# A change to a kernel

A Trainium2 kernel in raw Bass. Each change is traced through the code before it is run; then its result is given, and at the end why.

## The inputs

From the reference program:

~~~python
D_MODEL = 1024
BATCH = 1
SEQ = 256
DEPTH = 2
N_A_LAYERS = DEPTH // 2
N_B_LAYERS = DEPTH - N_A_LAYERS
PLE_DIM = 256
SSM_DIM = D_MODEL
SSM_GROUP_DIM = 16
SSM_GROUPS = SSM_DIM // SSM_GROUP_DIM
SSM_STATE = 64
SSM_CHUNK = 128
N_HEADS = 8
HEAD_DIM = 64
Q_BLOCK = 128
REL_BUCKETS = 32
REL_MAX_EXACT = REL_BUCKETS // 2
REL_MAX_DIST = 128
D_FF = 2816
CONV_WIDTH = 3
NEG_INF = -1e30
EPS = 1e-6
A_HEADS = 8
A_KV_HEADS = 2
A_WIDTH = A_HEADS * HEAD_DIM
A_KV_WIDTH = A_KV_HEADS * HEAD_DIM
IDX_HEADS = 4
IDX_DIM = 64
IDX_SCALE = (IDX_HEADS * IDX_DIM) ** -0.5
TOPK_MAX = 256
POOL_WINDOWS = (2, 4, 8, 16)
POOL_GROUP = 128
POOL_WIDTH = POOL_GROUP * len(POOL_WINDOWS)
EVEN_MIX_WIDTH = A_WIDTH + POOL_WIDTH
EVEN_IN_COLS = A_WIDTH + 2 * A_KV_WIDTH + IDX_HEADS * IDX_DIM + IDX_DIM + IDX_HEADS + POOL_WIDTH
C_HEADS = 16
C_WIDTH = C_HEADS * HEAD_DIM
D_FF_2 = -(-8 * D_MODEL // (3 * 256)) * 256
N_EVEN = (DEPTH + 1) // 2
N_ODD = DEPTH // 2
def setup_inputs(seed=0):
    out = dict(first_inputs(seed))
    for name, value in second_inputs(seed + 1).items():
        if name != "x":
            out[name + "_2"] = value
    return out
def setup_inputs(seed=0):
    import zlib
    import numpy as np
    out = dict(_drawn_inputs(seed))
    spreads = {}
    factors = {'ssm_norm': 3.835,
     'ssm_lambda_re': 8.0,
     'lambda_q1': 3.418,
     'lambda_k1': 4.62,
     'lambda_q2': 2.94,
     'lambda_k2': 4.326,
     'ple_norm': 3.691,
     'ev_q_norm_g_2': 8.0,
     'ev_k_norm_g_2': 8.0}
    for name, (base, spread) in spreads.items():
        noise = np.random.default_rng([zlib.crc32(name.encode()), seed]).standard_normal(out[name].shape)
        drawn = base * np.exp(spread * noise) if base else spread * noise
        out[name] = __import__('jax').numpy.asarray(drawn.astype(out[name].dtype))
    for name, factor in factors.items():
        out[name] = (out[name] * factor).astype(out[name].dtype)
    return out
~~~

## The kernel

This version passes the check below. Parts that the changes do not touch are left out, as marked.

~~~python
import math
from contextlib import ExitStack
import numpy as np
import concourse.bass as bass
from concourse import mybir
P = 128
D = 1024
T = 256
KT = D // P
TT = T // P
FF = 2816
STEPS = FF // (2 * P)
# ... lines 13 to 23 left out
RING = 6
SPLIT = 3
# ... lines 26 to 28 left out
START, BANK, N_SLOTS, _u = {}, {}, 0, 0
for _name, _n in STAGES:
    START[_name], BANK[_name] = N_SLOTS, _u
# ... lines 32 to 48 left out
class Count:
    def __init__(self, sem):
        self.sem, self.n, self.i, self.per = sem, 0, None, 0
    def value(self):
        return self.n if self.i is None else self.i * self.per + self.n
# ... lines 54 to 58 left out
class Counts:
    def __init__(self, eng, sems):
        self.eng, self.sems, self.c = eng, sems, {}
    def of(self, name):
        if name not in self.c:
            self.c[name] = Count(self.sems(name))
        return self.c[name]
    def up(self, ins, name):
        c = self.of(name)
        c.n += 1
        ins.then_inc(c.sem, 1)
    def up_and_wait(self, ins, name):
        self.up(ins, name)
        self.eng.wait_ge(self.of(name).sem, self.of(name).value())
# ... lines 73 to 76 left out
    def wait(self, name, k=1):
        c = self.of(name)
        c.n += k
        self.eng.wait_ge(c.sem, c.value())
# ... lines 81 to 87 left out
def program(nc, a, out):
# ... lines 89 to 91 left out
    with ctx:
        def sb(name, shape, dt=f32):
            return ctx.enter_context(nc.sbuf_tensor(name, shape, dt))
        ring = sb("ring", [P, RING, 2048])
        w_hi = sb("w_hi", [P, SPLIT, 2048], f32r)
        w_lo = sb("w_lo", [P, SPLIT, 2048], f32r)
        x = sb("x", [P, KT, T])
        sq = sb("sq", [P, KT, T])
        par = sb("par", [P, N_COLS])
        rstd = sb("rstd", [P, T])
        tok = sb("tok", [P, 4])
# ... lines 103 to 109 left out
        acc = ctx.enter_context(nc.psum_tensor("acc", [P, 4, 512], f32))
        up = [ctx.enter_context(nc.psum_tensor(f"up{i}", [P, 2, T], f32)) for i in range(2)]
        aux = [ctx.enter_context(nc.psum_tensor(f"aux{i}", [P, 512], f32)) for i in range(2)]
        eps, neg_lam, sub_g, lam_e = little[:, 0:1], little[:, 1:2], little[:, 2:3], little[:, 3:5]
        def pcol(name, lo=0, n=None):
            s, e = COLS[name]
            return par[:, s + lo:(s + lo + n) if n else e]
        ident, ones = pcol("ident"), pcol("ones")
        def gain(name, m):
            return pcol("gain", GAIN[name] * KT + m, 1)
        sems = {}
        def sem(name):
            if name not in sems:
                sems[name] = ctx.enter_context(nc.semaphore(name))
            return sems[name]
        ring_full = [sem(f"ring_full{i}") for i in range(RING)]
        DMAS = ["par", "x", "s5_par", "s5_mat", "s5_c", "s5_t", "pe0", "pe1", "bias_oh", "bias_w",
                "bias_r", "causal", "stickmask", "outd"]
        dma = {n: sem(f"dma_{n}") for n in DMAS}
# ... lines 129 to 141 left out
        (s_cs, s_sn, s_p, s_c, s_b, s_y, s_tmat, s_prep, s_mag, s_phi, s_e, s_t, s_init) = carve(
            (PAIRS, P), (PAIRS, P), (2, 2, 2 * T), (2, PAIRS, 32), (2, KT, P), (2, T), (P,), (3, PAIRS), (PAIRS,),
            (PAIRS,), (3, PAIRS), (2, 2, 2), (2, 2))
# ... lines 145 to 151 left out
        (d_k, d_q, d_v, d_bias, d_tmp, d_sq, d_l, d_a, d_at, d_st) = carve(
            (KT, T), (KT, T), (TT, D), (HEADS, T), (3, 2 * T), (2, 2 * T), (2, 2 * T), (2, T),
            (2, 2 * T), (64,))
        d_oh = mix[0:33, 0:384 + HEADS]
        (e_v, e_k, e_q, e_pl, e_tmp, e_sq, e_l, e_a, e_at, e_mask, e_causal, e_w, e_rel, e_st, e_m8,
         e_out, e_pa, e_cnt, e_pw) = carve(
            (TT, P), (T,), (4, T), (7, T), (3, 2 * T), (2, 2 * T), (2, 2 * T), (2, 2 * T), (4, 2 * T),
            (2, T), (2, T), (TT, 4), (T,), (64,), (8,), (2, T), (4, 16 + T), (4, T), (4, P))
# ... lines 160 to 165 stand in the diff
            return v.rearrange("p e (c t) -> p e c t", c=2)
        def local(table, n, k):
            return table[:, 2 * n:2 * n + 2].unsqueeze(2).broadcast_to([P, 2, k, P])
        def hi(name):
            return opnd[SET[name]][:, 0]
        def lo(name):
            return opnd[SET[name]][:, 1]
        block = ctx.enter_context(nc.Block())
        @block.sync
        def _(sp):
            def load(r, slot):
                sp.dma_start(ring[:, r], a["stream"][slot].rearrange("a p n -> (a p) n")).then_inc(ring_full[r], 16)
            sp.dma_start(par[:], a["par"]).then_inc(dma["par"], 16)
            sp.dma_start(x[:], a["x"]).then_inc(dma["x"], 16)
# ... lines 180 to 182 left out
            with sp.Fori(0, turns) as i:
                for r in range(RING):
                    sp.wait_ge(sem("w_ready"), i * RING + (r + 1))
                    load(r, bass.ds(i * RING + (RING + r), 1))
            for s in range(RING * (turns + 1), N_SLOTS):
                sp.wait_ge(sem("w_ready"), s - RING + 1)
                load(s % RING, slice(s, s + 1))
            c = Counts(sp, sem)
            for m in range(KT):
                c.wait("x_ready", 8 * 9 + 1 if m == 0 else 1)
                sp.dma_start(out[m], x[:, m]).then_inc(dma["outd"], 16)
            sp.wait_ge(dma["outd"], 16 * KT)
        @block.gpsimd
        def _(pool):
            c = Counts(pool, sem)
            def low_part(s, k=0):
                c.wait("w_hi_ready")
# ... lines 200 to 206 stand in the diff
                c.wait("s5_prod", 2)
                c.up(nc.gpsimd.tensor_tensor(m[:, :, 1], r[:, :, 0], m[:, :, 1], ALU.subtract), "s5_sum")
                c.up(nc.gpsimd.tensor_tensor(m[:, :, 0], m[:, :, 0], r[:, :, 1], ALU.add), "s5_sum")
# ... lines 210 to 214 left out
                c.up(nc.gpsimd.tensor_tensor(by_chunk(s_p[:, 0]), local(s_cs, n, 4), by_chunk(z), ALU.mult),
                     "s5_out_pool")
# ... lines 217 to 226 stand in the diff
                c.enter(i, w_hi_ready=RING, w_ready=RING)
                for k in range(RING):
                    low_part(first, k)
                c.leave(turns)
            for s in range(first + turns * RING, N_SLOTS):
                low_part(s)
        @block.scalar
        def _(act):
# ... lines 235 to 237 left out
            def high_part(s, i=None):
                dyn = 0 if i is None else i
                act.wait_ge(ring_full[s % RING], dyn * 16 + 16 * (s // RING + 1))
                if s >= SPLIT:
                    act.wait_ge(sem("mm_done"), dyn * RING + (s - SPLIT + 1))
                c.up(A(w_hi[:, s % SPLIT], ring[:, s % RING], ACT.Copy), "w_hi_ready")
            def high_parts_to(s):
                while ahead[0] <= min(s, N_SLOTS - 1):
                    high_part(ahead[0])
                    ahead[0] += 1
            def new_operand(name, squares=True):
                for m in range(KT):
                    if squares:
                        c.up(A(sq[:, m], x[:, m], ACT.Square), "sq_ready")
                    c.up(A(hi(name)[:, m], x[:, m], ACT.Copy, scale=gain(name, m)), "hi_ready")
            def from_psum(name, m, src, buf, scale=1.0):
                b = buf[:, m % 2]
                if m >= 2:
# ... lines 256 to 266 stand in the diff
            w = s_work
            c.up(A(w[:, 0], s_prep[:, 2], ACT.Exp), "dt")
            c.wait("s5_mu")
# ... lines 270 to 288 stand in the diff
                c.up_and_wait(A(s_cs[:, q], s_sn[:, q], ACT.Sin, scale=TWO_PI / 2), "s5_sin")
# ... lines 290 to 303 stand in the diff
            def operand_tile(name, m):
                c.wait("x_ready")
                c.up(A(sq[:, m], x[:, m], ACT.Square), "sq_ready")
                c.up(A(hi(name)[:, m], x[:, m], ACT.Copy, scale=gain(name, m)), "hi_ready")
            for m in range(KT):
                s = START["glu"] + m
                high_parts_to(s + 2)
                act.wait_ge(sem("mm_done"), s + 1)
# ... lines 312 to 344 left out
            def pe_operand(l):
                act.wait_ge(dma[f"pe{l}"], 16)
# ... lines 347 to 381 left out
            def attn_copy(n, at, per):
# ... lines 383 to 385 left out
                for j in range(per):
                    t = (n // 2) % 2
                    dst = at[:, per * t + j].rearrange("p (k q) -> p k q", k=2)[:, 0:nk, (n % 2) * P:(n % 2) * P + P]
                    c.up(A(dst, src[:, j, 0:nk], ACT.Copy), "at_sb")
            act.dma_start(f_pe[:, 0:2], a["p0"]).then_inc(dma["pe0"], 16)
# ... lines 391 to 393 left out
            S = START["kvq"]
            high_parts_to(S + 2)
            c.wait("mix_free")
# ... lines 397 to 403 stand in the diff
                high_parts_to(S + 4 + n + 2)
                norm_stats(n, d_tmp, d_sq, d_st, None, 8)
            high_parts_to(S + 14)
# ... lines 407 to 422 left out
            for m in range(KT):
                c.wait("o_norm")
                c.up(A(hi("diff")[:, m], sq[:, m], ACT.Copy, scale=sub_g), "hi_ready")
            residual("ffn1", START["wo"])
            act.dma_start(f_pe[:, 0:2], a["p1"]).then_inc(dma["pe1"], 16)
# ... lines 428 to 430 left out
            S = START["evin"]
            high_parts_to(S + 2)
            c.wait("mix_free")
# ... lines 434 to 440 stand in the diff
            high_parts_to(S + 9)
            for m in range(4):
                c.wait("pool_ps")
                from_psum("mixed", m, aux[m % 2][:, 0:T], e_out, pcol("pscale", m, 1))
            for n in range(8 + 2):
# ... lines 446 to 449 left out
                if n >= 5 and n % 2:
                    c.wait("pv")
                    h = (n - 5) // 2
                    from_psum("mixed", 4 + h, aux[h % 2][:, 0:T], e_out)
            c.wait("pv")
            from_psum("mixed", 7, aux[1][:, 0:T], e_out)
            residual("ffn2", START["evout"])
            ffn(2, "odd")
            S = START["qkv"]
            high_parts_to(S + 2)
# ... lines 460 to 466 stand in the diff
            nc.scalar.preload_act_table_set("natural_log_exp_and_others")
            for n in range(STICKS + 5):
                if n < STICKS:
                    c.wait("z_sb")
                    t = k_t[:, n % 2]
                    c.up_and_wait(A(t, k_z[:, n % 4], ACT.Abs), "act_step")
                    c.up_and_wait(A(t, t, ACT.Exp, scale=-1.0), "act_step")
                    c.up(A(t, t, ACT.Ln, bias=1.0), "log1p")
                if 3 <= n < STICKS + 3:
# ... lines 476 to 479 left out
                    c.up(A(k_a[:, h % 2], k_z[:, h % 4], ACT.Exp), "a_sb")
                if n >= 6 and n % 2 == 0:
                    m = n // 2 - 3
                    act.wait_ge(sem("stick_pv"), 2 * m + 2)
                    from_psum("stick", m, aux[m % 2][:, 0:T], k_out)
            residual("ffn3", START["out"])
            ffn(3, None)
        @block.vector
        def _(dve):
            c = Counts(dve, sem)
# ... lines 490 to 506 stand in the diff
            c.up(V.memset(eps, EPS), "eps")
            w = s_work
            lr, li = s_prep[:, 0], s_prep[:, 1]
            def less_whole_turns(dst, src, tmp):
                step(V.tensor_scalar(tmp, src, ROUND, -ROUND, ALU.add, ALU.add))
                step(V.tensor_tensor(dst, src, tmp, ALU.subtract))
            dve.wait_ge(dma["s5_par"], 16)
            c.wait("dt")
            c.up_and_wait(V.tensor_tensor(w[:, 1], lr, w[:, 0], ALU.mult), "s5_mu")
# ... lines 516 to 521 left out
            dve.wait_ge(dma["par"], 16)
            step(V.tensor_tensor(tok[:, 0:2], pcol("lam")[:, 0:2], pcol("lam")[:, 2:4], ALU.mult))
            c.up(V.tensor_scalar(sub_g, pcol("subln"), 1.0 - LAM_INIT, None, ALU.mult), "lam_prod")
            def s5_turns(g):
                q = slice(8 * g, 8 * g + 8)
                step(V.tensor_tensor(s_cs[:, q], s_tmat.unsqueeze(1).broadcast_to([P, 8, P]),
                                     s_phi[:, q].unsqueeze(2).broadcast_to([P, 8, P]), ALU.mult))
                less_whole_turns(s_sn[:, q], s_cs[:, q], s_sn[:, q])
                c.tell("s5_frac")
            def s5_cosines(g):
                q = slice(8 * g, 8 * g + 8)
                c.wait("s5_half")
                step(V.tensor_scalar(s_cs[:, q], s_cs[:, q], -2.0, 1.0, ALU.mult, ALU.add))
                c.tell("s5_tables")
            dve.wait_ge(dma["s5_t"], 16)
# ... lines 537 to 549 stand in the diff
                if s == 2:
                    c.wait("mag")
                    c.wait("s5_sc", 4)
                    step(V.tensor_tensor(w[:, 6], w[:, 5], w[:, 5], ALU.mult))
                    step(V.tensor_scalar(w[:, 6], w[:, 6], -2.0, 1.0, ALU.mult, ALU.add))
                    step(V.tensor_tensor(w[:, 6], w[:, 6], s_mag, ALU.mult))
                    step(V.tensor_scalar(w[:, 6], w[:, 6], -1.0, None, ALU.add))
# ... lines 557 to 572 left out
                    dve.wait_ge(dma["s5_c"], 16)
                    cr, ci, t0, t1 = (s_raw[:, k] for k in range(4))
                    fr = w[:, 9].unsqueeze(2).broadcast_to([P, PAIRS, 32])
                    fi = w[:, 10].unsqueeze(2).broadcast_to([P, PAIRS, 32])
                    step(V.tensor_tensor(t0, cr, fr, ALU.mult))
                    step(V.tensor_tensor(t1, ci, fi, ALU.mult))
                    step(V.tensor_tensor(s_c[:, 0], t0, t1, ALU.subtract))
                    step(V.tensor_tensor(t0, cr, fi, ALU.mult))
                    step(V.tensor_tensor(t1, ci, fr, ALU.mult))
# ... lines 582 to 588 stand in the diff
                if n:
                    c.wait("s5_sum", 2)
                if n >= 3:
                    c.wait("s5_out_pool")
                bu = acc[:, 2 * (n % 2):2 * (n % 2) + 2].rearrange("p e (k t) -> p e k t", t=P)
                c.up(V.tensor_tensor(by_chunk(s_m[:, n % 3]), local(s_cs, n, 4), bu, ALU.mult), "s5_prod")
                c.up(V.tensor_tensor(by_chunk(s_m[:, 3]), local(s_sn, n, 4), bu, ALU.mult), "s5_prod")
            def s5_scans(n):
                z = s_m[:, n % 3]
                def scans(chunk):
# ... lines 599 to 605 left out
                    dve.wait_ge(sem("s5_scanned"), c.of("s5_scanned").value())
# ... lines 607 to 624 left out
            def s5_output(m):
                dve.wait_ge(sem("s5_y"), 2 * m + 2)
                c.up_and_wait(V.scalar_tensor_tensor(s_y[:, 0], sq[:, m], pcol("dskip", m, 1), aux[m % 2][:, 0:T],
                                                     ALU.mult, ALU.add), "s5_ysum")
            def s5_low(m):
                c.wait("hi_ready")
                c.up(V.tensor_tensor(lo("s5")[:, m], s_y[:, 1], hi("s5")[:, m].bitcast(f32), ALU.subtract), "lo_ready")
# ... lines 632 to 646 left out
            for m in range(KT):
                c.wait("gated")
                step(V.tensor_tensor(f_h[:, 0], up[m % 2][:, 0], f_gg[:, 0], ALU.mult))
                c.tell("up_free")
                c.up_and_wait(V.tensor_tensor(x[:, m], x[:, m], f_h[:, 0], ALU.add), "x_ready")
                if m:
                    low_tile("ffn0", m - 1)
            low_tile("ffn0", KT - 1)
            def ffn(l, end):
                S = START[f"ffn{l}"]
                conv = l < 2
# ... lines 658 to 664 stand in the diff
                    us = f_u[:, 0:2, 2:258]
                    if conv:
                        over_rms(us, u)
                        for t in range(2):
# ... lines 669 to 677 left out
                            ins = V.scalar_tensor_tensor(f_c[:, t], f_u[:, t, 0:256], w4[0], f_c[:, t], ALU.mult, ALU.add)
                            if t == 0:
                                c.up_and_wait(ins, "g_ready")
# ... lines 681 to 691 left out
                    c.up_and_wait(V.tensor_tensor(hl, f_h[:, 0], hh.bitcast(f32), ALU.subtract), "h_ready")
# ... lines 693 to 704 left out
                for m in range(KT):
                    if m % 2 == 0:
                        c.wait("acc_bank") if m < KT - 2 else dve.wait_ge(sem("mm_done"), S + 33)
                    c.up_and_wait(V.tensor_tensor(x[:, m], x[:, m], acc[:, m // 2, (m % 2) * T:(m % 2) * T + T],
                                                  ALU.add), "x_ready")
                    if m and end:
                        low_tile(end, m - 1)
                if end:
                    low_tile(end, KT - 1)
            def pe_operand():
                for k in range(2):
                    c.wait("pe_hi")
                    c.up(V.tensor_tensor(opnd[1][:, 1, 6 + k], f_pe[:, k], opnd[1][:, 0, 6 + k].bitcast(f32),
                                         ALU.subtract), "pe_ready")
# ... lines 719 to 725 stand in the diff
                    dve.wait_ge(sem("mm_done"), S + (0 if g == 0 else g + 1) + 1)
                    over_rms(f_u[:, b:b + 2, 2:258], (u0 + g) % 2)
                    c.tell("ple_u")
                    if g == 0:
                        dve.wait_ge(sem("mm_done"), S + 2)
                    c.wait("gated")
                    step(V.tensor_tensor(f_c[:, b:b + 2], f_c[:, b:b + 2],
                                         acc[:, g].rearrange("p (a t) -> p a t", a=2), ALU.mult))
                    for e in range(2):
                        m = 2 * g + e
                        c.up_and_wait(V.tensor_tensor(x[:, m], x[:, m], f_c[:, b + e], ALU.add), "x_ready")
                        if m:
                            low_tile(ends[0], m - 1)
                low_tile(ends[0], KT - 1)
# ... lines 740 to 746 stand in the diff
                    for e in range(2):
                        m = 2 * g + e
                        c.up_and_wait(V.tensor_tensor(x[:, m], x[:, m], up[(u0 + g) % 2][:, e], ALU.add), "x_ready")
                        if m:
                            low_tile(name, m - 1)
                    c.tell("up_free")
                low_tile(name, KT - 1)
            def values(s, u, dst, n):
                dve.wait_ge(sem("mm_done"), s + 1)
                for t in range(TT):
                    step(V.tensor_scalar(dst[:, t], up[u][:, t, 0:n], tok[:, 2 + t:3 + t], None, ALU.mult))
            def head_norm(n, count, S, u0, tmp, st, last):
                if n < count:
                    dve.wait_ge(sem("mm_done"), S + n + 1)
# ... lines 761 to 769 left out
            def softmax_head(n, lbuf, st, bias):
# ... lines 771 to 775 left out
                c.up_and_wait(V.scalar_tensor_tensor(L, S2, HD ** -0.5, bias.unsqueeze(1).broadcast_to([P, 2, nk]),
                                                     ALU.mult, ALU.add), "scores_read")
                c.up(V.tensor_reduce(st[:, 40 + 2 * b:42 + 2 * b], L, AX.X, ALU.max, negate=True), "neg_max")
            def softmax_tail(n, lbuf, abuf, st, diff):
# ... lines 780 to 787 left out
                if diff:
                    step(V.tensor_tensor(r[:, 1:2], r[:, 1:2], neg_lam, ALU.mult))
                    step(V.tensor_scalar(L[:, 1], L[:, 1], r[:, 1:2], None, ALU.mult))
                    c.up(V.scalar_tensor_tensor(abuf[:, b, 0:nk], L[:, 0], r[:, 0:1], L[:, 1], ALU.mult, ALU.add),
# ... lines 792 to 796 left out
                dve.wait_ge(sem("probs"), c.of("probs").value())
            pe_operand()
            ffn(0, "ple0")
            ple(0, ["kv", "q"])
# ... lines 801 to 807 stand in the diff
            c.wait("rstd")
            def diff_normed(n):
                dst = (d_k if n % 2 == 0 else d_q)[:, 2 * (n // 2):2 * (n // 2) + 2]
                c.up_and_wait(V.scalar_tensor_tensor(dst, d_tmp[:, n % 3].rearrange("p (a t) -> p a t", a=2),
                                                     pcol("qk", n % 2, 1),
                                                     acc[:, n % 2].rearrange("p (a t) -> p a t", a=2),
# ... lines 814 to 816 left out
            dve.wait_ge(dma["bias_r"], 16)
            for n in range(2 * HEADS + 1):
                if n < 2 * HEADS:
                    h = n // 2
                    bias = d_bias[:, h, 0:T] if n % 2 else d_bias[:, h, P:T]
# ... lines 822 to 827 left out
            for m in range(KT):
                if m % 2 == 0:
                    c.wait("o_bc")
                c.up_and_wait(V.tensor_tensor(sq[:, m], sq[:, m], acc[:, m // 2, (m % 2) * T:(m % 2) * T + T],
                                              ALU.mult), "o_norm")
                c.wait("hi_ready")
                c.up(V.scalar_tensor_tensor(lo("diff")[:, m], sq[:, m], sub_g, hi("diff")[:, m].bitcast(f32),
                                            ALU.mult, ALU.subtract), "lo_ready")
            residual("ffn1", START["wo"], BANK["wo"])
            pe_operand()
# ... lines 838 to 844 stand in the diff
                step(V.tensor_scalar(e_w[:, t], up[u0 % 2][:, t, P:P + 4], tok[:, 2 + t:3 + t], 1.0 / 16,
                                     ALU.mult, ALU.mult))
            c.tell("up_free")
            c.wait("rstd")
            def even_normed(n):
                src = e_tmp[:, n % 3].rearrange("p (a t) -> p a t", a=2)
                bc = acc[:, n % 2].rearrange("p (a t) -> p a t", a=2)
                if n == 0:
                    step(V.tensor_copy(e_pl[:, 0], src[:, 1]))
                    c.up_and_wait(V.scalar_tensor_tensor(e_k, src[:, 0], pcol("evqk", 0, 1), bc[:, 0],
                                                         ALU.mult, ALU.mult), "qk_ready")
                else:
                    c.up_and_wait(V.scalar_tensor_tensor(e_q[:, 2 * n - 2:2 * n], src, pcol("evqk", 1, 1), bc,
# ... lines 858 to 860 left out
            for n in range(3):
                dve.wait_ge(sem("mm_done"), S + 5 + n)
# ... lines 863 to 873 left out
            dve.wait_ge(dma["causal"], 48)
            for g in range(4):
                step(V.tensor_tensor(e_cnt[:, g], e_cnt[:, g], (e_pa if g % 2 else e_pb)[:, g, 16:], ALU.mult))
            c.up_and_wait(V.tensor_tensor(e_cnt, e_cnt, e_pl[:, 3:7], ALU.subtract), "pooled")
# ... lines 878 to 902 left out
            low_of("mixed", 7, e_out)
            residual("ffn2", START["evout"], BANK["evout"])
# ... lines 905 to 911 stand in the diff
            c.wait("rstd")
            for n in range(8):
                dve.wait_ge(sem("mm_done"), S + 5 + n)
# ... lines 915 to 917 left out
            dve.wait_ge(dma["stickmask"], 32)
# ... lines 919 to 943 left out
        def _(pe):
            c = Counts(pe, sem)
            MM = nc.tensor.matmul
            used = [0]
            def slot_ready(s, i=None):
                pe.wait_ge(sem("w_ready"), s + 1 if i is None else i * 6 + (s + 1))
            def bank(i=None, loop_uses=0):
                u = used[0]
                used[0] += 1
                if u >= 2:
                    pe.wait_ge(sem("up_free"), u - 1 if i is None else i * 4 + (u - 1))
                return up[u % 2]
            def three(o, l_hi, l_lo, r_hi, r_lo, start, stop):
                MM(o, l_hi, r_hi, start=start, stop=False, skip_group_check=True)
                MM(o, l_lo, r_hi, start=False, stop=False, skip_group_check=True)
                return MM(o, l_hi, r_lo, start=False, stop=stop, skip_group_check=True)
            def up_slot(name, s, i=None, fresh=False, tiles=2):
# ... lines 961 to 963 left out
                for k in range(KT):
                    if fresh:
                        c.wait("hi_ready")
# ... lines 967 to 972 left out
            def token_slot(name, s, fresh=False):
# ... lines 974 to 976 left out
                for k in range(KT):
                    if fresh:
                        c.wait("hi_ready")
# ... lines 980 to 985 left out
                c.up(ins, "mm_done")
            def down_slot(s, ops, first, last, i=None, each=False):
                slot_ready(s, i)
                b = s % SPLIT
                for m in range(KT):
                    for k in range(2):
                        w = slice((8 * k + m) * P, (8 * k + m + 1) * P)
                        ins = three(acc[:, m // 2, (m % 2) * T:(m % 2) * T + T], w_hi[:, b, w], w_lo[:, b, w],
                                    opnd[1][:, 0, ops + k], opnd[1][:, 1, ops + k],
                                    first and k == 0 and m % 2 == 0, last and k == 1)
# ... lines 996 to 1036 stand in the diff
                c.wait("s5_out_pool")
                if n % 2 == 0 and m >= 2:
                    c.wait("s5_ysum")
                for part, order in ((0, (0, 1)), (1, (1, 0))):
                    for e in range(2):
                        q = 2 * b + e
                        for k in range(2):
                            ins = MM(aux[m % 2][32 * q:32 * q + 32, 0:T], s_c[:, order[k], 2 * n + e],
# ... lines 1045 to 1052 left out
            for n in range(2 * KT + 1):
                if n + 2 < 2 * KT:
                    s5_in(n + 2)
                if n == 0:
                    c.wait("s5_tables", 4)
                if n:
                    s5_out(n - 1)
            S = START["glu"]
            for m in range(KT):
                up_slot("s5", S + m, fresh=(m == 0))
            def ffn(l, name):
                S = START[f"ffn{l}"]
                assert used[0] == BANK[f"ffn{l}"]
# ... lines 1066 to 1072 stand in the diff
                    c.wait("h_ready", 2)
                    ins = down_slot(s, 2 * parity, first, last, i, each)
                    c.up(ins, "mm_done")
# ... lines 1076 to 1079 left out
                with pe.Fori(0, 4) as i:
                    c.enter(i, h_ready=4, mm_done=6)
# ... lines 1082 to 1088 left out
            def ple(l):
                S = START[f"ple{l}"]
                assert used[0] == BANK[f"ple{l}"]
                up_slot(f"ple{l}", S, fresh=True)
                rms()
# ... lines 1094 to 1100 stand in the diff
                c.wait("hn_sq")
                for e in range(2):
                    for t in range(TT):
                        col = 16 * (n % 2) + 4 * t + 2 * e
                        ins = MM(aux[0][:, col:col + 2], sqb[:, n % 2, e * T + t * P:e * T + (t + 1) * P],
# ... lines 1106 to 1117 left out
            def transposes(n, abuf, per):
# ... lines 1119 to 1122 left out
                for j in range(per):
                    for k in range(nk):
                        o = 4 // per * j + k
                        ins = nc.tensor.transpose(up[n % 2][:, o // 2, (o % 2) * P:(o % 2 + 1) * P],
                                                  abuf[:, n % 2, j * T + k * P:j * T + (k + 1) * P], ident)
                c.up(ins, "at_ps")
            def head_values(h, o, v, at, rows):
                MM(o[:, 0:T], v[:, 0], at[:, 0:T], start=True, stop=False, skip_group_check=True)
                return MM(o[:, P:T], v[:, 1], at[:, T + P:2 * T], start=False, stop=True, skip_group_check=True)
            ffn(0, "ffn0")
            ple(0)
            S = START["kvq"]
            assert used[0] == BANK["kvq"]
            token_slot("kv", S, fresh=True)
# ... lines 1137 to 1145 stand in the diff
            c.wait("lo_ready", 8)
            for n in range(8 + 2):
                if n < 8:
# ... lines 1149 to 1187 left out
            for m in range(KT):
                for t in range(TT):
                    ins = MM(acc[:, m // 2, (m % 2) * T + t * P:(m % 2) * T + (t + 1) * P],
                             d_st[:, 16 + 2 * m + t:17 + 2 * m + t].broadcast_to([P, P]), ident,
# ... lines 1192 to 1194 left out
            S = START["wo"]
            assert used[0] == BANK["wo"]
            for g in range(4):
                up_slot("diff", S + g, fresh=(g == 0))
            ffn(1, "ffn1")
            ple(1)
# ... lines 1201 to 1209 stand in the diff
                    if n == 4:
                        c.wait("qk_ready")
                    head_bc(n - 2, e_st)
# ... lines 1213 to 1216 left out
            for qb in range(2):
# ... lines 1218 to 1225 left out
                if qb == 0:
                    c.wait("pooled")
                    for g in range(4):
                        if g >= 2:
                            c.wait("hi_ready")
# ... lines 1231 to 1242 left out
            for n in range(8 + 3):
# ... lines 1244 to 1247 left out
                if n >= 4 and n % 2 == 0:
                    h = n // 2 - 2
                    pe.wait_ge(sem("at_sb"), at0 + 4 * (h + 1))
                    c.wait("hi_ready")
                    for e in range(2):
# ... lines 1253 to 1256 left out
                        ins = MM(o[:, P:T], e_v[:, 1, HD * e:HD * e + HD], at[:, T + P:2 * T], start=False, stop=True,
                                 tile_position=(0, HD * e), skip_group_check=True)
                    c.up(ins, "pv")
            S = START["evout"]
            assert used[0] == BANK["evout"]
            c.wait("hi_ready", 2)
            c.wait("lo_ready", 8)
            for g in range(4):
                up_slot("mixed", S + g)
            ffn(2, "ffn2")
# ... lines 1267 to 1275 stand in the diff
                up_slot("odd", S + 4 + n)
            pe.wait_ge(dma["stickmask"], 32)
            c.wait("stick_qk", 8)
            for n in range(STICKS + 4):
                if n < STICKS:
                    m, r = n // 2, slice(HD * (n % 2), HD * (n % 2) + HD)
                    if n >= 2:
                        c.wait("z_sb")
                    MM(acc[:, n % 2, 0:T], k_k[r, m, 0:P], k_q[r, m, 0:T], start=True, stop=True)
                    c.up(MM(acc[:, n % 2, T:T + P], k_k[r, m, P:T], k_q[r, m, P:T], start=True, stop=True), "z_ps")
# ... lines 1286 to 1295 left out
                if n >= 4:
# ... lines 1297 to 1299 left out
                    if h % 2 == 0 and m >= 2:
                        c.wait("hi_ready")
# ... lines 1302 to 1309 left out
            c.wait("hi_ready", 2)
# ... lines 1311 to 1330 left out
def _stream(i):
    s = [_up(c) for c in _pieces(i["ssm_w_in"][0])]
    glu = i["ssm_w_glu"][0]
# ... lines 1334 to 1432 left out
~~~

## The check

Each version is built for the chip and then run in the instruction-level simulator with its race detector on. The run must end, and the outputs must be finite and agree with the reference within bounds. A version can fail by a data race, a semaphore race, a deadlock, NaN or inf, wrong values, a read of memory that it has not written, or a refusal by the build. The simulator fills memory that was never written with NaN and refuses most reads of bytes that still belong to an earlier tile.

## Change 1, to the kernel above

~~~diff
--- before.py
+++ after.py
@@ -160,6 +160,7 @@
         e_pb = mix[:, 3328:3328 + 4 * (16 + T)].rearrange("p (a b) -> p a b", a=4)
         (k_k, k_q, k_v, k_mask, k_tri, k_z, k_t, k_b, k_a, k_out) = carve(
             (KT, T), (KT, T), (TT, D), (384,), (P,), (4, 384), (2, 384), (2, 384), (2, 384), (2, T))
+        b_hi, b_lo = (v[:, START["w_in"] + 2].rearrange("p (r m c) -> p r m c", r=2, m=KT) for v in (w_hi, w_lo))
         def by_chunk(v):
             return v.rearrange("p e k (c t) -> p e (k c) t", c=2)
         def chunks(v):
@@ -200,7 +201,9 @@
                 r, b = (s + k) % RING, (s + k) % SPLIT
                 c.up(nc.gpsimd.tensor_tensor(w_lo[:, b], ring[:, r], w_hi[:, b].bitcast(f32), ALU.subtract),
                      "w_ready")
-            for s in range(START["glu"]):
+            c.wait("w_hi_ready")
+            c.wait("w_ready")
+            for s in range(1, START["glu"]):
                 low_part(s)
             def sums(n):
                 m, r = s_m[:, n % 3], s_m[:, 3]
@@ -217,10 +220,12 @@
             for n in range(2 * KT + 1):
                 if n < 2 * KT:
                     sums(n)
-                if n in (5, 8, 11):
-                    low_part(START["glu"] + n // 3 - 1)
+                if n == KT:
+                    low_part(START["glu"])
                 if n:
                     products(n - 1)
+            for s in range(START["glu"] + 1, START["glu"] + SPLIT):
+                low_part(s)
             first = START["glu"] + SPLIT
             turns = (N_SLOTS - first) // RING
             with pool.Fori(0, turns) as i:
@@ -256,11 +261,14 @@
                     act.wait_ge(sem("lo_ready"), KT * UNIT[name] + m - 1)
                 c.up_and_wait(A(b, src, ACT.Copy, scale=scale), "act_step")
                 c.up(A(hi(name)[:, m], b, ACT.Copy), "hi_ready")
-            def rms():
+            def rms(tokens=False):
+                nc.scalar.preload_act_table_set("natural_log_exp_and_others")
                 c.wait("ssq")
-                c.up(A(tok[:, 0:2], aux[0][:, 0:2], ACT.Sqrt, scale=1.0 / D, bias=eps), "rms")
-                c.wait("rstd_bc")
-                c.up(A(rstd[:], aux[1][:, 0:T], ACT.Copy), "rstd")
+                c.up_and_wait(A(rstd[:], aux[1][:, 0:T], ACT.Ln, scale=1.0 / D, bias=eps), "act_step")
+                c.up(A(rstd[:], rstd[:], ACT.Exp, scale=-0.5), "rstd")
+                if tokens:
+                    c.up_and_wait(A(tok[:, 2:4], aux[0][:, 0:2], ACT.Ln, scale=1.0 / D, bias=eps), "act_step")
+                    c.up(A(tok[:, 2:4], tok[:, 2:4], ACT.Exp, scale=-0.5), "rstd_tok")
             act.dma_start(s_prep, a["s5_par"]).then_inc(dma["s5_par"], 16)
             act.dma_start(s_tmat, a["tmat"]).then_inc(dma["s5_t"], 16)
             act.wait_ge(dma["s5_par"], 16)
@@ -270,19 +278,21 @@
             c.up(A(s_mag, w[:, 1], ACT.Exp), "mag")
             act.wait_ge(dma["par"], 16)
             act.wait_ge(dma["x"], 16)
-            new_operand("ssm")
-            high_parts_to(0)
+            for m in range(KT):
+                c.up(A(hi("ssm")[:, m], x[:, m], ACT.Copy, scale=gain("ssm", m)), "hi_ready")
+            high_parts_to(1)
+            for m in range(KT):
+                c.up(A(sq[:, m], x[:, m], ACT.Square), "sq_ready")
             act.dma_start(s_raw[:, 0:2, :, :], a["s5_c"]).then_inc(dma["s5_c"], 16)
             act.dma_start(s_b, a["s5_b"]).then_inc(dma["s5_mat"], 16)
-            high_parts_to(1)
             c.wait("lam_sum")
             c.up(A(lam_e, aux[1][:, 0:2], ACT.Exp), "lam_exp")
+            high_parts_to(2)
             c.wait("s5_turn")
             c.up(A(w[:, 4], s_phi, ACT.Sin, scale=TWO_PI), "s5_sc")
             c.up(A(w[:, 5], s_phi, ACT.Sin, scale=TWO_PI / 2), "s5_sc")
             c.up(A(s_e[:, 2], w[:, 12], ACT.Sin, scale=TWO_PI), "s5_sc")
             c.up(A(w[:, 13], w[:, 12], ACT.Sin, scale=TWO_PI / 2), "s5_sc")
-            high_parts_to(2)
             def s5_tables(g):
                 q = slice(8 * g, 8 * g + 8)
                 c.wait("s5_frac")
@@ -290,14 +300,23 @@
                 c.up(A(s_sn[:, q], s_sn[:, q], ACT.Sin, scale=TWO_PI), "s5_sin")
                 c.up(A(s_cs[:, q], s_cs[:, q], ACT.Square), "s5_half")
             s5_tables(0)
-            s5_tables(1)
             c.wait("eps")
             rms()
             high_parts_to(3)
-            s5_tables(2)
-            s5_tables(3)
-            high_parts_to(START["glu"] + SPLIT - 1)
+            for g in range(1, 4):
+                s5_tables(g)
+            act.wait_ge(dma["s5_mat"], 16)
+            act.wait_ge(sem("mm_done"), 3)
+            c.up(A(b_hi, s_b, ACT.Copy), "b_hi")
+            c.wait("s5_c_ready")
             for m in range(KT):
+                act.wait_ge(sem("up_free"), m // 2 + 1)
+                c.up(A(hi("s5")[:, m], sq[:, m], ACT.Copy), "u_hi")
+            high_parts_to(START["glu"])
+            for m in range(KT):
+                if m == KT - 1:
+                    act.wait_ge(sem("s5_bu"), 2 * KT)
+                    high_parts_to(START["glu"] + SPLIT - 1)
                 c.wait("s5_ysum")
                 c.up_and_wait(A(s_y[:, 1], s_y[:, 0], ACT.Gelu_apprx_tanh), "act_step")
                 c.up(A(hi("s5")[:, m], s_y[:, 1], ACT.Copy), "hi_ready")
@@ -397,7 +416,7 @@
             act.dma_start(d_oh, a["bias_oh"]).then_inc(dma["bias_oh"], 16)
             c.wait("bias_sb")
             act.dma_start(a["scratch"], d_sq[0:HEADS, 0, 0:384].unsqueeze(1).broadcast_to([HEADS, P, 384])).then_inc(dma["bias_w"], 16)
-            rms()
+            rms(True)
             act.wait_ge(dma["bias_w"], 16)
             act.dma_start(d_bias, a["scratch_toeplitz"]).then_inc(dma["bias_r"], 16)
             for n in range(8 + 1):
@@ -434,7 +453,7 @@
             act.dma_start(e_causal, a["causal"]).then_inc(dma["causal"], 16)
             act.dma_start(e_cnt, a["count"]).then_inc(dma["causal"], 16)
             act.dma_start(e_pw, a["pool_w"]).then_inc(dma["causal"], 16)
-            rms()
+            rms(True)
             for n in range(3 + 1):
                 high_parts_to(S + 1 + n + 2)
                 norm_stats(n, e_tmp, e_sq, e_st, None, 3)
@@ -460,7 +479,7 @@
             c.wait("mix_free")
             act.dma_start(k_mask, a["stickmask"]).then_inc(dma["stickmask"], 16)
             act.dma_start(k_tri, a["tri"]).then_inc(dma["stickmask"], 16)
-            rms()
+            rms(True)
             for s in range(S, S + 12):
                 high_parts_to(s + 2)
             high_parts_to(S + 14)
@@ -490,17 +509,22 @@
             V = nc.vector
             def step(ins):
                 c.up_and_wait(ins, "dve_step")
-            def low_tile(name, m):
+            def low_tile(name, m, squares=True):
                 c.wait("hi_ready")
                 c.up(V.scalar_tensor_tensor(lo(name)[:, m], x[:, m], gain(name, m), hi(name)[:, m].bitcast(f32),
                                             ALU.mult, ALU.subtract), "lo_ready")
+                if squares:
+                    add_square(m)
             def low_of(name, m, buf):
                 c.wait("hi_ready")
                 c.up(V.tensor_tensor(lo(name)[:, m], buf[:, m % 2], hi(name)[:, m].bitcast(f32), ALU.subtract),
                      "lo_ready")
-            def rms():
-                c.wait("rms")
-                c.up_and_wait(V.reciprocal(tok[:, 2:4], tok[:, 0:2]), "rstd_tok")
+            def add_square(m):
+                c.wait("sq_ready")
+                if m > 1:
+                    dve.wait_ge(sem("sq_sum"), c.of("sq_sum").value())
+                if m:
+                    c.up(V.tensor_tensor(sq[:, 0], sq[:, 0], sq[:, m], ALU.add), "sq_sum")
             def over_rms(dst, u):
                 c.up_and_wait(V.tensor_tensor(dst, up[u][:], rstd[:].unsqueeze(1).broadcast_to([P, 2, T]), ALU.mult),
                               "up_free")
@@ -537,13 +561,16 @@
             s5_turns(0)
             dve.wait_ge(dma["x"], 16)
             for m in range(KT):
-                low_tile("ssm", m)
+                low_tile("ssm", m, squares=False)
+            c.wait("w_hi_ready")
+            c.up(V.tensor_tensor(w_lo[:, 0], ring[:, 0], w_hi[:, 0].bitcast(f32), ALU.subtract), "w_ready")
+            for m in range(KT):
+                add_square(m)
             s5_turns(1)
             c.wait("lam_exp")
             step(V.tensor_tensor(neg_lam, little[:, 4:5], little[:, 3:4], ALU.subtract))
             step(V.tensor_scalar(neg_lam, neg_lam, -LAM_INIT, None, ALU.add))
             s5_turns(2)
-            rms()
             s5_turns(3)
             c.wait("rstd")
             for s in range(4):
@@ -582,7 +609,12 @@
                     c.up_and_wait(V.tensor_tensor(s_c[:, 1], t0, t1, ALU.add), "s5_c_ready")
                 dve.wait_ge(sem("mm_done"), START["w_in"] + s + 1)
                 over_rms(sq[:, 2 * s:2 * s + 2], s % 2)
+            c.wait("b_hi")
+            c.up(V.tensor_tensor(b_lo, s_b, b_hi.bitcast(f32), ALU.subtract), "b_lo")
             for g in range(4):
+                c.wait("u_hi", 2)
+                q = slice(2 * g, 2 * g + 2)
+                c.up(V.tensor_tensor(lo("s5")[:, q], sq[:, q], hi("s5")[:, q].bitcast(f32), ALU.subtract), "u_lo")
                 s5_cosines(g)
             def s5_products(n):
                 c.wait("s5_bu")
@@ -658,7 +690,6 @@
                 if conv:
                     for t in range(2):
                         step(V.memset(f_u[:, t, 0:2], 0.0))
-                rms()
                 c.wait("rstd")
                 def tile(s, k, u, i, n, parity, part):
                     dve.wait_ge(sem("mm_done"), s + k + 1 if i is None else i * 6 + (s + k + 1))
@@ -719,7 +750,6 @@
             def ple(l, ends):
                 S = START[f"ple{l}"]
                 u0 = BANK[f"ple{l}"]
-                rms()
                 c.wait("rstd")
                 for g in range(4):
                     b = 2 * (g % 2)
@@ -740,7 +770,7 @@
                 c.tell("mix_free")
                 for name in ends[1:]:
                     for m in range(KT):
-                        low_tile(name, m)
+                        low_tile(name, m, squares=False)
             def residual(name, S, u0):
                 for g in range(4):
                     dve.wait_ge(sem("mm_done"), S + g + 1)
@@ -801,7 +831,7 @@
             S, u0 = START["kvq"], BANK["kvq"]
             c.wait("bias_ps")
             c.up(V.tensor_copy(d_sq[0:HEADS, 0, 0:384], aux[0][0:HEADS, 0:384]), "bias_sb")
-            rms()
+            c.wait("rstd_tok")
             for g in range(4):
                 values(S + g, (u0 + g) % 2, d_v[:, :, g * 256:(g + 1) * 256], 256)
                 c.tell("up_free")
@@ -838,7 +868,7 @@
             ffn(1, "ple1")
             ple(1, ["even"])
             S, u0 = START["evin"], BANK["evin"]
-            rms()
+            c.wait("rstd_tok")
             dve.wait_ge(sem("mm_done"), S + 1)
             for t in range(TT):
                 step(V.tensor_scalar(e_v[:, t], up[u0 % 2][:, t, 0:P], tok[:, 2 + t:3 + t], None, ALU.mult))
@@ -905,7 +935,7 @@
             ffn(2, "odd")
             c.tell("mix_free")
             S, u0 = START["qkv"], BANK["qkv"]
-            rms()
+            c.wait("rstd_tok")
             for g in range(4):
                 values(S + g, (u0 + g) % 2, k_v[:, :, g * 256:(g + 1) * 256], 256)
                 c.tell("up_free")
@@ -996,41 +1026,35 @@
                     if each and m % 2 and m < KT - 1:
                         c.up(ins, "acc_bank")
                 return ins
-            def rms():
-                c.wait("sq_ready", 8)
-                for t in range(TT):
-                    for k in range(KT):
-                        ins = MM(aux[0][:, t:t + 1], sq[:, k, t * P:(t + 1) * P], ones[:, 0:1],
-                                 start=(k == 0), stop=(k == KT - 1))
+            def rms(tokens=False):
+                c.wait("sq_sum", KT - 1)
+                ins = MM(aux[1][:, 0:T], ones, sq[:, 0], start=True, stop=True)
+                if tokens:
+                    for t in range(TT):
+                        ins = MM(aux[0][:, t:t + 1], sq[:, 0, t * P:(t + 1) * P], ones[:, 0:1], start=True, stop=True)
                 c.up(ins, "ssq")
-            def rms_out():
-                c.wait("rstd_tok")
-                for t in range(TT):
-                    ins = MM(aux[1][:, t * P:(t + 1) * P], tok[:, 2 + t:3 + t].broadcast_to([P, P]), ident,
-                             start=True, stop=True)
-                c.up(ins, "rstd_bc")
             pe.wait_ge(dma["par"], 16)
             c.wait("lam_prod")
             c.up(MM(aux[1][:, 0:2], ones, tok[:, 0:2], start=True, stop=True), "lam_sum")
             S = START["w_in"]
             up_slot("ssm", S, fresh=True)
+            c.wait("lam_exp")
             rms()
             up_slot("ssm", S + 1)
-            rms_out()
             up_slot("ssm", S + 2)
             up_slot("ssm", S + 3)
-            pe.wait_ge(dma["s5_mat"], 16)
-            c.wait("s5_c_ready")
+            c.wait("b_lo")
             def s5_in(n):
                 m, b = n // 2, n % 2
-                if n % 2 == 0:
-                    pe.wait_ge(sem("up_free"), m // 2 + 1)
+                if n % 4 == 0:
+                    c.wait("u_lo")
                 if n >= 2:
                     c.wait("s5_prod", 2)
                 for e in range(2):
                     r = slice(32 * (2 * b + e), 32 * (2 * b + e) + 32)
                     for k in range(2):
-                        ins = MM(acc[:, 2 * b + e, k * T:(k + 1) * T], s_b[r, k, m], sq[r, m], start=True, stop=True)
+                        ins = three(acc[:, 2 * b + e, k * T:(k + 1) * T], b_hi[r, k, m], b_lo[r, k, m],
+                                    hi("s5")[r, m], lo("s5")[r, m], True, True)
                 c.up(ins, "s5_bu")
             def s5_out(n):
                 m, b = n // 2, n % 2
@@ -1066,7 +1090,6 @@
                 up_slot(name, S, fresh=True)
                 rms()
                 up_slot(name, S + 1)
-                rms_out()
                 up_slot(name, S + 2)
                 up_slot(name, S + 3)
                 def down(s, parity, first=False, last=False, i=None, each=False):
@@ -1094,7 +1117,6 @@
                 c.wait("pe_ready", 2)
                 ins = down_slot(S + 1, 6, True, True)
                 c.up(ins, "mm_done")
-                rms_out()
                 for g in range(1, 4):
                     up_slot(f"ple{l}", S + g + 1)
             def head_stats(n, sqb):
@@ -1137,9 +1159,8 @@
             pe.wait_ge(dma["bias_oh"], 16)
             c.up(MM(aux[0][0:HEADS, 0:384], d_oh[:, 384:384 + HEADS], d_oh[:, 0:384], start=True, stop=True), "bias_ps")
             c.wait("bias_sb")
-            rms()
+            rms(True)
             token_slot("kv", S + 1)
-            rms_out()
             token_slot("kv", S + 2)
             token_slot("kv", S + 3)
             c.wait("hi_ready", 8)
@@ -1201,9 +1222,8 @@
             S = START["evin"]
             assert used[0] == BANK["evin"]
             token_slot("even", S, fresh=True)
-            rms()
+            rms(True)
             up_slot("even", S + 1)
-            rms_out()
             for n in range(1, 6):
                 up_slot("even", S + 1 + n)
                 if 2 <= n <= 4:
@@ -1267,9 +1287,8 @@
             S = START["qkv"]
             assert used[0] == BANK["qkv"]
             token_slot("odd", S, fresh=True)
-            rms()
+            rms(True)
             token_slot("odd", S + 1)
-            rms_out()
             token_slot("odd", S + 2)
             token_slot("odd", S + 3)
             for n in range(8):
~~~

### Trace

1. Hunks in order.
- `b_hi, b_lo`: 2048-column views of `w_hi[:, 2]` and `w_lo[:, 2]`.
- GpSimd: slot 0 low part removed, two waits added; low parts of glu slots moved.
- ACT `rms`: Ln/Exp from `aux[1]` into `rstd`, optionally `aux[0]` into `tok[:, 2:4]`; sems `rms` and `rstd_bc` vanish.
- ACT prologue: order of operands, squares, Sin tables; new `b_hi`, `u_hi`; `s5_bu` wait; three `rms(True)`.
- DVE: `add_square` on `sq[:, 0]`, sem `sq_sum`; slot 0 low part; `b_lo`, `u_lo`; `rms()` replaced by `rstd_tok` waits or dropped.
- PE: `rms` from `sq[:, 0]`, `rms_out` removed, `s5_in` with `three`.

2. Views. `r=2, m=KT`, c=128 gives 2·8·128 = 2048, the row length, and `s_b` is (2, KT, P). `START["w_in"]` is the first stage, since `high_part(0)` feeds it and `_stream` begins with `ssm_w_in`; index 2 is inside SPLIT = 3. With four w_in slots (`for s in range(4)`), glu starts at 4.

3. Who owns bank 2 of `w_hi`/`w_lo`? Stream slot 2, then slot 5. ACT writes `b_hi` after `act.wait_ge(sem("mm_done"), 3)`, so slot 2's matmuls are finished, and with them GpSimd's read of `w_hi[:, 2]` (its `w_ready` preceded the matmul). DVE writes `b_lo` after `c.wait("b_hi")`. Slot 5's high part comes from `high_parts_to(START["glu"] + SPLIT - 1)`, behind `act.wait_ge(sem("s5_bu"), 2 * KT)`: 16 increments, one per `s5_in`. The earlier call `high_parts_to(START["glu"])` reaches slot 4 only, bank 1, with mm_done ≥ 2. GpSimd's `low_part(5)` follows `w_hi_ready` of slot 5. Closed by the 16.

4. Does the s5_bu wait deadlock? At m = 7, ACT has finished m = 0..6. `s5_in(15)` is issued in PE trip n = 13, ahead of `s5_out(12)`; it needs `s5_prod` of earlier n, thus `s5_sum` from GpSimd. GpSimd at n = 8 does `low_part(4)`, which needs `w_hi_ready` 5, given by ACT before its m loop. Slots 5 and 6 on GpSimd come after its loop, so they hold nothing back. `s5_ysum` for m ≤ 5, which PE needs for reuse of `aux`, depends on nothing at ACT's m = 7. No cycle.

5. `w_ready` now has two incrementers. DVE gives the first after `c.wait("w_hi_ready")`. GpSimd does `c.wait("w_hi_ready")` and `c.wait("w_ready")`, bringing its own counters to 1 each, and only then adds for slot 1. So value 1 can come only from DVE, and GpSimd's next increment reaches 2. PE's `s + 1` and SP's reload waits keep their meaning: the reload of ring 0 waits for w_ready 1, after DVE's read. No semaphore race.

6. Squares. `add_square(0)` waits `sq_ready`; m = 1 adds into `sq[:, 0]` (sq_sum 1); m = 2 waits sq_sum ≥ 1 before adding; m = 7 waits 6 and gives 7. PE waits `KT - 1` = 7. Producers and consumers: ssm, ffn0, ple0, kv, ffn1, ple1, even, ffn2, odd, ffn3 each have eight squares and one `rms`. The `ends[1:]` operands pass `squares=False`, as does ssm, whose eight adds are explicit. In `operand_tile`, the square precedes the high part, so DVE's order hi_ready then sq_ready cannot block.

7. May ACT overwrite `sq` or `rstd` early? DVE's adds finish before sq_sum 7, then ssq, then `rstd`. `over_rms` into `sq` follows `c.wait("rstd")`. ACT's Ln into `rstd` waits for the new ssq, which follows DVE's last add, which follows DVE's last `over_rms`, itself waited. Ordered.

8. Sums. `ones` as stationary in `MM(aux[1][:, 0:T], ones, sq[:, 0])` is [P, P], as its use in the lam sum shows, so every partition receives the total per token. exp(-0.5·ln(ss/D + eps)) is the reciprocal square root. The token form `MM(aux[0][:, t:t + 1], sq[:, 0, ...], ones[:, 0:1])` puts tokens on partitions. Each is a single start/stop group; start clears bits, not data, by the Trainium skill's PSUM page, so column 0 survives column 1's start. In-place Exp follows `up_and_wait` on the Ln. `eps` is awaited before the first `rms`.

9. Removed `rms_out` also ordered PE behind the reads of `aux`. First use: `aux[1][:, 0:2]` holds the lam sums that ACT reads; PE now has `c.wait("lam_exp")` before `rms()`. Next, `head_stats` writes `aux[0]` columns from 0 on; it waits `hn_sq`. ACT's `norm_stats` comes after `rms(True)`, whose Ln of `aux[0]` is an `up_and_wait`; the line that raises `hn_sq` is left out, but head norms need the new `rstd` or statistics from ACT's path. `s5_out` writes `aux` after `b_lo`, hence after `b_hi`, hence after the first Ln. In kvq, PE waits `bias_sb` before `rms(True)`. At odd, the next `aux` writes depend on ACT's later `a_sb`. No bank conflict found.

10. `rstd_tok`: raised by ACT in kvq, evin, qkv and awaited by DVE in the same three. PE's wait on it is gone with `rms_out`. `rstd` still rises once per `rms`.

11. Prologue progress. ACT: tables(0), `rms`, `high_parts_to(3)` (mm_done ≥ 1), tables 1..3, then mm_done ≥ 3. PE slot 2 needs `up_free` 1, from DVE's `over_rms` after `rstd`, already given by ACT. DVE's `s5_turns` wait for nothing from ACT in the printed lines; `mag` and `s5_sc` are raised early. DVE's b_hi wait stands after all four `over_rms`. `lam_exp` on ACT needs `lam_sum`, which PE issues first. No cycle.

12. `u_hi` writes `hi("s5")` before the scan phase. `act.wait_ge(sem("up_free"), m // 2 + 1)` covers `sq[:, 2g:2g+2]`. Is the operand set free? `SET` and the views of `s_raw` and `s_m` are left out. ACT waits `s5_c_ready`, after the last printed use of `s_raw`. `s_m` is live when the original writes `hi("s5")[:, 0]`, so a full overlap there is excluded. If ssm shared the set, slot 3 could still be reading it; nothing printed settles `SET`.

13. Reuse of `hi("s5")[:, m]` by Gelu: it follows `s5_ysum` m, after `s5_y` 2m + 2, after `s5_out(2m+1)`, later on PE than `s5_in(2m+1)`. The TensorE page says matmuls start and complete in program order, so the reads are over. DVE's `lo("s5")` rewrite follows the same chain.

14. `s5_in`: u_lo is awaited at n = 0, 4, 8, 12, four increments, each covering m = n//2 and the next. Rows 32(2b+e) and bank 2b+e pair one row tile with one bank, so no two row tiles share a bank. k = 1's start clears bits after k = 0's three matmuls are complete. Both operands are f32r, rounded by ACT and DVE writes. The dropped lo·lo term is negligible. `s_c` is finished before `b_lo` on DVE, so the dropped PE wait is covered.

15. Weighing: no fault follows from the printed lines. The riskiest access is `b_hi`/`b_lo` in weight bank 2, closed by mm_done 3 on one side and `act.wait_ge(sem("s5_bu"), 2 * KT)` on the other. The remaining doubt is the unseen placement of `hi("s5")`, which could make a data race. The forecast is a pass.

Verdict before the run: it passes the check (chance of passing: 83 in 100).

### Result

The version passed the check.

## Why change 1 passed

A near version failed with a data race:

~~~text
PsumBankConflict: PSUM bank conflict (core 0): PE WRITE(aux1) and the earlier Activation READ(aux1) both use PSUM bank 7, partitions 0-31, and nothing orders them: the earlier instruction is Activation instruction #25 and engine PE is only synchronized with Activation instructions through #22.
Prior Instruction I-339 : ACT Activation wait:S[lam_sum]>=1 out=[dt.float32@little_set+3:[[8, 128], [1, 2]]] in=[dt.float32@aux1_set:[[512, 128], [1, 2]], 0, 1, 0] func=ActivationFunctionType.Exp  update:S[lam_exp]++1
[cut]
~~~

From that version to this one:

~~~diff
--- before.py
+++ after.py
@@ -1039,4 +1039,5 @@
             S = START["w_in"]
             up_slot("ssm", S, fresh=True)
+            c.wait("lam_exp")
             rms()
             up_slot("ssm", S + 1)
~~~

The easiest place to break was PSUM bank reuse around `aux[1]`. PE first writes the lam sums, `MM(aux[1][:, 0:2], ones, tok[:, 0:2], ...)`, and ACT reads them with `A(lam_e, aux[1][:, 0:2], ACT.Exp)`, which raises `lam_exp`. The change makes `rms` write the whole statistic straight into `aux[1][:, 0:T]`, and it removes `rms_out`, whose `c.wait("rstd_tok")` had stood in front of the old write to that bank. That wait reached back through ACT's Sqrt, which ACT issued after the Exp.

The new `rms` waits only for `c.wait("sq_sum", KT - 1)`. Those seven adds come from DVE, whose `add_square` calls stand before its own `c.wait("lam_exp")`, so they say nothing about the Exp. The added `c.wait("lam_exp")` before `rms()` on PE closes this.

The near version lacks exactly that line. Its message names a PE write of `aux1` against the earlier ACT read I-339, which waits on `lam_sum` and updates `lam_exp`: bank 7, PE synchronized with ACT only through #22 while the read is #25. The rule, that two engines may not touch one bank and quadrant unordered, is in the message and on the Trainium skill's PSUM page.

The trace in hindsight. The forecast was right. Step 9 decided it: it saw that removing `rms_out` removed an ordering and closed the first `aux[1]` reuse with `c.wait("lam_exp")`. Step 15 nevertheless ranked the weight-bank views as riskiest.

Step 11's "`s5_turns` wait for nothing from ACT in the printed lines" is true of `s5_turns` itself but incomplete: ahead of `s5_turns(1)` DVE waits for `hi_ready`, `w_hi_ready` and `sq_ready`, and ahead of `s5_turns(2)` it runs `c.wait("lam_exp")`; the absence of a cycle still holds, since ACT raises all of these before tables(0). Step 6 miscounts in "whose eight adds are explicit": the eight `add_square` calls make seven adds, since the call for m = 0 only waits.

Step 9's `hn_sq` and `a_sb` claims and step 12's `SET` rested on left-out lines. The pass settles the doubt of step 12 for the checker, not for the chip.

To carry over. When a change removes a PE block together with its wait and moves a PSUM write earlier, find each earlier reader of that bank on another engine and name the remaining wait that orders the write after it.
